# Host-side blocked layout for the MoE up-projection weights, and the DMA sources that stream expert weights

A Trainium2 kernel in raw Bass, reviewed for correctness before it was run.

## The reference

~~~python
import jax, jax.numpy as jnp
from jax import lax
import numpy as np
D_MODEL = 1024
BATCH = 1
SEQ = 256
DEPTH = 2
N_MEM = 256
BRANCH_WIDTH = 512
N_BRANCH = 3
MLA_HEADS = 8
MLA_NOPE = 64
MLA_ROPE = 32
MLA_QK = MLA_NOPE + MLA_ROPE
MLA_V = BRANCH_WIDTH // MLA_HEADS
Q_RANK = 384
KV_RANK = 256
ROPE_THETA = 10000.0
Q_BLOCK = 128
SG_CHUNK = 128
SG_GROUPS = 4
SG_WIDTH = BRANCH_WIDTH
X_HEADS = 4
X_HEAD_DIM = BRANCH_WIDTH // X_HEADS
D_FF = 2688
N_EXPERTS = 8
TOP_K = 2
D_FF_EXPERT = 3584
N_DENSE = (DEPTH + 1) // 2
N_MOE = DEPTH // 2
EPS = 1e-6
P_DQ = Q_RANK
P_DKV = KV_RANK
P_KR = MLA_ROPE
P_SG = 2 * SG_WIDTH
P_XQ = X_HEADS * X_HEAD_DIM
P_GATE = N_BRANCH * D_MODEL
P_TOTAL = P_DQ + P_DKV + P_KR + P_SG + P_XQ + P_GATE
SPLITS = [P_DQ, P_DQ + P_DKV, P_DQ + P_DKV + P_KR, P_DQ + P_DKV + P_KR + P_SG,
          P_DQ + P_DKV + P_KR + P_SG + P_XQ]
kernel_name = 'hybrid_mla_sgmlp_mem_moe_encoder'
def rmsnorm(x, g):
    xf = x.astype(jnp.float32)
    y = xf * lax.rsqrt(jnp.mean(xf * xf, axis=-1, keepdims=True) + EPS)
    return (y * g.astype(jnp.float32)).astype(x.dtype)
def rope(t, positions):
    r = t.shape[-1]
    inv_freq = 1.0 / (ROPE_THETA ** (jnp.arange(0, r, 2, dtype=jnp.float32) / r))
    ang = positions.astype(jnp.float32)[..., None] * inv_freq
    cos = jnp.cos(ang)[:, :, None, :]
    sin = jnp.sin(ang)[:, :, None, :]
    tf = t.astype(jnp.float32)
    t1, t2 = tf[..., : r // 2], tf[..., r // 2:]
    out = jnp.concatenate([t1 * cos - t2 * sin, t1 * sin + t2 * cos], axis=-1)
    return out.astype(t.dtype)
def mla_branch(c_q_raw, c_kv_raw, k_r_raw, positions, g_q, g_kv, w_uq, w_uk, w_uv):
    b, s, _ = c_q_raw.shape
    c_q = rmsnorm(c_q_raw, g_q)
    q = (c_q @ w_uq).reshape(b, s, MLA_HEADS, MLA_QK)
    q = jnp.concatenate([q[..., :MLA_NOPE], rope(q[..., MLA_NOPE:], positions)], axis=-1)
    q = q * (MLA_QK ** -0.5)
    c_kv = rmsnorm(c_kv_raw, g_kv)
    k_nope = (c_kv @ w_uk).reshape(b, s, MLA_HEADS, MLA_NOPE)
    v = (c_kv @ w_uv).reshape(b, s, MLA_HEADS, MLA_V)
    k_rope = rope(k_r_raw[:, :, None, :], positions)
    k = jnp.concatenate([k_nope, jnp.broadcast_to(k_rope, (b, s, MLA_HEADS, MLA_ROPE))], axis=-1)
    qb = q.reshape(b, s // Q_BLOCK, Q_BLOCK, MLA_HEADS, MLA_QK).transpose(1, 0, 2, 3, 4)
    def attend(q_blk):
        sc = jnp.einsum('bqhd,bkhd->bhqk', q_blk, k).astype(jnp.float32)
        pr = jax.nn.softmax(sc, axis=-1).astype(v.dtype)
        return jnp.einsum('bhqk,bkhd->bqhd', pr, v)
    o = lax.map(attend, qb)
    return o.transpose(1, 0, 2, 3, 4).reshape(b, s, MLA_HEADS * MLA_V)
def spatial_gating_branch(z, g_v, w_s, b_s):
    b, s, _ = z.shape
    z = jax.nn.gelu(z)
    u, v = z[..., :SG_WIDTH], z[..., SG_WIDTH:]
    v = rmsnorm(v, g_v)
    vc = v.reshape(b, s // SG_CHUNK, SG_CHUNK, SG_GROUPS, SG_WIDTH // SG_GROUPS)
    sg = jnp.einsum('gij,bnjgc->bnigc', w_s, vc) + b_s.T[None, None, :, :, None]
    return u * sg.reshape(b, s, SG_WIDTH)
def memory_branch(q_raw, mem_n, w_mkv):
    b, s, _ = q_raw.shape
    q = q_raw.reshape(b, s, X_HEADS, X_HEAD_DIM) * (X_HEAD_DIM ** -0.5)
    kv = mem_n @ w_mkv
    m = kv.shape[1]
    k = kv[..., :BRANCH_WIDTH].reshape(b, m, X_HEADS, X_HEAD_DIM)
    v = kv[..., BRANCH_WIDTH:].reshape(b, m, X_HEADS, X_HEAD_DIM)
    sc = jnp.einsum('bshd,bmhd->bhsm', q, k).astype(jnp.float32)
    pr = jax.nn.softmax(sc, axis=-1).astype(v.dtype)
    return jnp.einsum('bhsm,bmhd->bshd', pr, v).reshape(b, s, BRANCH_WIDTH)
def swiglu(h, w1, w3, w2):
    return (jax.nn.silu(h @ w1) * (h @ w3)) @ w2
def moe_swiglu(h, w_router, w1, w3, w2):
    logits = (h @ w_router).astype(jnp.float32)
    top_v, top_i = lax.top_k(logits, TOP_K)
    wts = jax.nn.softmax(top_v, axis=-1)
    combine = jnp.sum(jax.nn.one_hot(top_i, N_EXPERTS, dtype=jnp.float32) * wts[..., None], axis=-2)
    combine = combine.astype(h.dtype)
    out = jnp.zeros_like(h)
    for e in range(N_EXPERTS):
        out = out + combine[..., e:e + 1] * swiglu(h, w1[e], w3[e], w2[e])
    return out
def setup_inputs(seed: int = 0) -> dict:
    key = jax.random.key(seed)
    ks = iter(jax.random.split(key, 40))
    f32 = jnp.float32
    def nrm(shape, fan_in):
        return jax.random.normal(next(ks), shape, f32) * (fan_in ** -0.5)
    def gain(shape):
        return 1.0 + 0.02 * jax.random.normal(next(ks), shape, f32)
    x = jax.random.normal(next(ks), (BATCH, SEQ, D_MODEL), f32)
    mem = jax.random.normal(next(ks), (BATCH, N_MEM, D_MODEL), f32)
    positions = jnp.broadcast_to(jnp.arange(SEQ, dtype=jnp.int32), (BATCH, SEQ))
    return {
        'x': x,
        'mem': mem,
        'positions': positions,
        'g_mix': gain((DEPTH, D_MODEL)),
        'w_in': nrm((DEPTH, D_MODEL, P_TOTAL), D_MODEL),
        'g_q': gain((DEPTH, Q_RANK)),
        'g_kv': gain((DEPTH, KV_RANK)),
        'w_uq': nrm((DEPTH, Q_RANK, MLA_HEADS * MLA_QK), Q_RANK),
        'w_uk': nrm((DEPTH, KV_RANK, MLA_HEADS * MLA_NOPE), KV_RANK),
        'w_uv': nrm((DEPTH, KV_RANK, MLA_HEADS * MLA_V), KV_RANK),
        'g_sg': gain((DEPTH, SG_WIDTH)),
        'w_s': nrm((DEPTH, SG_GROUPS, SG_CHUNK, SG_CHUNK), SG_CHUNK),
        'b_s': gain((DEPTH, SG_GROUPS, SG_CHUNK)),
        'g_mem': gain((D_MODEL,)),
        'w_mkv': nrm((DEPTH, D_MODEL, 2 * BRANCH_WIDTH), D_MODEL),
        'w_br': nrm((DEPTH, N_BRANCH, BRANCH_WIDTH, D_MODEL), BRANCH_WIDTH),
        'b_gate': 0.02 * jax.random.normal(next(ks), (DEPTH, N_BRANCH, D_MODEL), f32),
        'w_out': nrm((DEPTH, D_MODEL, D_MODEL), D_MODEL),
        'g_ffn': gain((DEPTH, D_MODEL)),
        'dense_w1': nrm((N_DENSE, D_MODEL, D_FF), D_MODEL),
        'dense_w3': nrm((N_DENSE, D_MODEL, D_FF), D_MODEL),
        'dense_w2': nrm((N_DENSE, D_FF, D_MODEL), D_FF),
        'w_router': nrm((N_MOE, D_MODEL, N_EXPERTS), D_MODEL),
        'moe_w1': nrm((N_MOE, N_EXPERTS, D_MODEL, D_FF_EXPERT), D_MODEL),
        'moe_w3': nrm((N_MOE, N_EXPERTS, D_MODEL, D_FF_EXPERT), D_MODEL),
        'moe_w2': nrm((N_MOE, N_EXPERTS, D_FF_EXPERT, D_MODEL), D_FF_EXPERT),
        'g_final': gain((D_MODEL,)),
    }
def reference(x, mem, positions, g_mix, w_in, g_q, g_kv, w_uq, w_uk, w_uv, g_sg, w_s, b_s,
              g_mem, w_mkv, w_br, b_gate, w_out, g_ffn, dense_w1, dense_w3, dense_w2,
              w_router, moe_w1, moe_w3, moe_w2, g_final):
    b, s, d = x.shape
    mem_n = rmsnorm(mem, g_mem)
    for l in range(DEPTH):
        h = rmsnorm(x, g_mix[l])
        p = h @ w_in[l]
        c_q, c_kv, k_r, z_sg, q_x, gate_logits = jnp.split(p, SPLITS, axis=-1)
        y_a = mla_branch(c_q, c_kv, k_r, positions, g_q[l], g_kv[l], w_uq[l], w_uk[l], w_uv[l])
        y_b = spatial_gating_branch(z_sg, g_sg[l], w_s[l], b_s[l])
        y_c = memory_branch(q_x, mem_n, w_mkv[l])
        ys = jnp.stack([y_a, y_b, y_c], axis=2)
        yd = jnp.einsum('bsnw,nwd->bsnd', ys, w_br[l])
        gates = jax.nn.sigmoid(gate_logits.reshape(b, s, N_BRANCH, d) + b_gate[l])
        x = x + jnp.sum(gates * yd, axis=2) @ w_out[l]
        h = rmsnorm(x, g_ffn[l])
        if l % 2 == 0:
            j = l // 2
            x = x + swiglu(h, dense_w1[j], dense_w3[j], dense_w2[j])
        else:
            j = l // 2
            x = x + moe_swiglu(h, w_router[j], moe_w1[j], moe_w3[j], moe_w2[j])
    return rmsnorm(x, g_final)
_drawn_inputs = setup_inputs
def setup_inputs(seed=0):
    import zlib
    import numpy as np
    out = dict(_drawn_inputs(seed))
    spreads = {}
    factors = {'g_q': 6.596,
     'g_kv': 5.954,
     'g_sg': 9.946,
     'g_mem': 8.0,
     'b_gate': 4.501,
     'g_final': 7.881,
     'b_s': 7.286,
     'g_ffn': 3.768}
    for name, (base, spread) in spreads.items():
        noise = np.random.default_rng([zlib.crc32(name.encode()), seed]).standard_normal(out[name].shape)
        drawn = base * np.exp(spread * noise) if base else spread * noise
        out[name] = __import__('jax').numpy.asarray(drawn.astype(out[name].dtype))
    for name, factor in factors.items():
        out[name] = (out[name] * factor).astype(out[name].dtype)
    return out
~~~

## The kernel before

This version passed the check below.

Parts that the change does not touch are left out, as marked.

~~~python
import itertools
from contextlib import ExitStack
import numpy as np
import concourse.bass as bass
from concourse import mybir
F32 = mybir.dt.float32
F32R = mybir.dt.float32r
I32 = mybir.dt.int32
U32 = mybir.dt.uint32
ALU = mybir.AluOpType
ACT = mybir.ActivationFunctionType
AX_X = mybir.AxisListType.X
P = 128
CAP = 128
RAW = 7
MIX_RAW = 3
SPLIT = 3
EARLY = 4
SLOT = 2048
HALF = 512
EPS = 1e-6
TWO_PI = 6.283185307179586
# ... lines 23 to 108 left out
            turn[0] = 0
        else:
            take(("logT", l), bank=4)
            take(("logits", l), bank=5)
            take(("rank", l), bank=4)
            take(("most", l), bank=5)
            take(("rows0", l, 0), bank=7)
            take(("rows0", l, 1), bank=6)
            def expert_banks(phase):
                order = []
                if phase in ("head", "over"):
                    order += [("rows", 0, 7), ("rows", 1, 6)] if phase == "over" else []
                    order += [("e1", 0, 0), ("e3", 0, 1)]
                for b in range(1, nblk if phase != "head" else 0):
                    order += [("e1", b, 0), ("eT", b - 1, 2)]
                    if phase == "loop" and b == nblk - 1:
                        order += [("rows", 0, 7), ("rows", 1, 6)]
                    order.append(("e3", b, 1))
                    if b == 1:
                        order += [("ey", 0, 4), ("ey", 1, 5)]
                if phase == "loop":
                    order += [("e1", 0, 0), ("eT", nblk - 1, 2), ("e3", 0, 1)]
                elif phase != "head":
                    order += [("eT", nblk - 1, 2), ("selT", 0, 3)] + [("scatter", n, n) for n in range(4)]
                return order
            for phase, times in (("head", 1), ("loop", 7), ("last", 1), ("over", 8)):
                start = list(used)
                for kind, n, bank in expert_banks(phase):
                    used[bank] += 1
                    groups[phase, kind, n] = Group(bank, used[bank])
                for kind, n, bank in expert_banks(phase):
                    groups[phase, kind, n].per = used[bank] - start[bank]
                for bank in range(8):
                    used[bank] += (used[bank] - start[bank]) * (times - 1)
    return groups
PER_FILL = 18
def filled(i):
    return 1 + i // 8, i // 4 % 2, i % 4
def mixer_steps(heads, x_heads):
    steps = []
    fill = list(range(16))
    for i in range(x_heads + 2):
        if i < x_heads:
            steps.append(("ms", i))
        if i == 0:
            steps += [("k", 0), ("k", 1), ("v", 0), ("v", 1)]
        if 1 <= i <= x_heads:
            steps.append(("mpT", i - 1))
        if i >= 2:
            steps.append(("mo", i - 2))
        steps.append(("fill", fill.pop(0)))
    for n in range(2):
        for t in range(2):
            steps += [("qT", t, n), ("kT", t, n)]
    for i in range(heads + 2):
        if i < heads:
            steps.append(("as", i))
        if 1 <= i <= heads:
            steps.append(("apT", i - 1))
        if i >= 2:
            steps.append(("O", i - 2))
        steps.append(("fill", fill.pop(0)))
    assert not fill
    return steps
def build(nc, x, mem, positions, g_mix, w_in, g_q, g_kv, w_uq, w_uk, w_uv, g_sg, w_s, b_s, g_mem,
          w_mkv, w_br, b_gate, w_out, g_ffn, dense_w1, dense_w3, dense_w2, w_router, moe_w1, moe_w3,
          moe_w2, g_final, out):
    DEPTH, D, PT = w_in.shape
    SEQ = x.shape[1]
    QR, KVR = g_q.shape[1], g_kv.shape[1]
    SG = g_sg.shape[1]
    G = w_s.shape[1]
    NBR, BW = w_br.shape[1], w_br.shape[2]
    NOPE, ROPE, H, XH = 64, 32, 8, 4
    QK = NOPE + ROPE
    FD, FE, NE = dense_w1.shape[2], moe_w1.shape[3], moe_w1.shape[1]
    T, KD = SEQ // P, D // P
    KB = BW // P
    FCD, FCM = FD // P, FE // P
    BD, BM = 2, 4
    ND, NM = -(-FCD // BD), FCM // BM
    W = SLOT // KD
    assert T == 2 and KD == 8 and W == 256 and NM * BM == FCM and NM % 2 == 1
    C_KV, C_SG = QR, QR + KVR + ROPE
    C_XQ = C_SG + 2 * SG
    C_GATE = C_XQ + BW
    JOBS = NE * (-(-SEQ // CAP))
    QS, XS = QK ** -0.5, (BW // XH) ** -0.5
    steps = mixer_steps(H, XH)
    groups = plan_psum(DEPTH, H, XH, FCD, NM)
    with ExitStack() as ctx:
        def sb(name, shape, dt=F32):
            return ctx.enter_context(nc.sbuf_tensor(name, shape, dt))
        def sem(name):
            return ctx.enter_context(nc.semaphore(name))
        banks = [ctx.enter_context(nc.psum_tensor(f"bank{i}", [P, HALF], F32)) for i in range(8)]
        products = sem("products")
        bank_free = [sem(f"bank_free{i}") for i in range(8)]
        raw = sb("raw", [P, RAW, SLOT])
        whi = sb("whi", [P, SPLIT, SLOT], F32R)
        wlo = sb("wlo", [P, SPLIT, SLOT], F32R)
        x_sb = sb("x_sb", [P, T, D])
        hn = sb("hn", [P, T, D])
        hT = [sb(f"hT_{i}", [P, KD, SEQ], F32R) for i in ("hi", "lo")]
        mT = [sb(f"mT_{i}", [P, KD, SEQ], F32R) for i in ("hi", "lo")]
        yT = [sb(f"yT_{i}", [P, 2, KB, SEQ], F32R) for i in ("hi", "lo")]
        cqkv = sb("cqkv", [P, T, QR + KVR + ROPE])
        cT = sb("cT", [P, 5, SEQ])
        sgv = sb("sgv", [P, T * SG])
        qxT = sb("qxT", [P, XH, SEQ])
        mkT = sb("mkT", [P, XH, SEQ])
        mv = sb("mv", [P, T, BW])
        pbuf = sb("pbuf", [P, T * D])
        ident = sb("ident", [P, P])
        lower = sb("lower", [P, P])
        ones = sb("ones", [P, P])
        iota_e = sb("iota_e", [P, NE])
        n_vec = 2 * DEPTH * KD + DEPTH * (3 + 2 + G)
        cols = sb("cols", [P, n_vec + KD])
        inv_freq = sb("inv_freq", [P, ROPE // 2])
        pos_i = sb("pos_i", [P, T], I32)
        pos_f = sb("pos_f", [P, T])
        cos_t = sb("cos_t", [P, T, ROPE // 2])
        sin_t = sb("sin_t", [P, T, ROPE // 2])
        sumsq = sb("sumsq", [P, 12])
        rin = sb("rin", [P, 10])
        nr = sb("nr", [P, 2, 10])
        rmax = sb("rmax", [P, 2, T])
        nmax = sb("nmax", [P, 2, T])
        rsum = sb("rsum", [P, 2, T])
        rrec = sb("rrec", [P, 2, T])
        asum = sb("asum", [P, T, H])
        arec = sb("arec", [P, T, H])
        wrt = sb("wrt", [P, KD, NE])
        logits = sb("logits", [P, T, NE])
        top_v = sb("top_v", [P, T, 8])
        top_i = sb("top_i", [P, T, 8], U32)
        top_f = sb("top_f", [P, T, 8])
        gap = sb("gap", [P, 4, T])
        hot = sb("hot", [P, 2, T, NE])
        mask = sb("mask", [P, T, NE])
        iota_cap = sb("iota_cap", [P, CAP])
        comb = sb("comb", [P, T, NE])
        rank = sb("rank", [P, T, JOBS])
        cur = sb("cur", [P, 2, T])
        place = sb("place", [P, T, NE])
        spot = sb("spot", [P, 2, T, NE])
        slot_f = sb("slot_f", [P, 2, T])
        slot_i = sb("slot_i", [P, 2, T], I32)
        most = sb("most", [P, 2])
        more = sb("more", [P, 1], I32)
# ... lines 260 to 266 left out
        probT = pbuf[:, 2 * T * SEQ:].rearrange("p (n t s) -> p n t s", n=2, t=T)
        junk, pT_flat = pbuf[:, 0:2 * HALF], pbuf[:, 2 * HALF:]
        uT = junk.rearrange("p (g s) -> p g s", g=G)
        mixed = pT_flat.rearrange("p (t c) -> p t c", t=T)
# ... lines 271 to 281 left out
        gated_tmp = sgv[:, :].rearrange("p (t c) -> p t c", t=T)
        gate_rows = [cqkv[:, h, 0:HALF] for h in range(2)] + [pbuf[:, h * HALF:(h + 1) * HALF] for h in range(2)]
        vec_rows = sgv[0:n_vec, 0:P]
        gain_rows = cqkv[0:KD, 0, 0:P]
# ... lines 286 to 288 left out
        next_memT = [v[:, :, :, :].rearrange("p n k s -> p (n k) s") for v in yT]
        silu_m, g32_m = sgv[:, 0:HALF], sgv[:, HALF:]
        gated_m = [v[:, :, 0:2, :].rearrange("p n a s -> p n (a s)") for v in yT]
        hselT = [v[:, :, 2:4, :].rearrange("p n a s -> p n (a s)") for v in yT]
# ... lines 293 to 302 left out
        rows_by_slot = nc.dram_tensor("rows_by_slot", [JOBS, CAP, D], F32, kind="Internal").ap()
        y_by_slot = nc.dram_tensor("y_by_slot", [JOBS, CAP, D], F32, kind="Internal").ap()
# ... lines 305 to 357 left out
        zeros_made = sem("zeros_made")
        gain_row_in = sem("gain_row_in")
        rows_scaled = sem("rows_scaled")
        slots_known = sem("slots_known")
        dispatched = sem("dispatched")
        slots_moved = sem("slots_moved")
        picked_in = sem("picked_in")
        x_summed = sem("x_summed")
        ey_hi = sem("ey_hi")
        cur_ready = sem("cur_ready")
        sel_ready = sem("sel_ready")
        y_hi = sem("y_hi")
        y_final = sem("y_final")
        first_final = sem("first_final")
        row_inv = sem("row_inv")
        def rows(w, c0, c1, r0=0, r1=None):
            r1 = w.shape[0] if r1 is None else r1
            return w[r0:r1, c0:c1].rearrange("(k p) c -> p k c", p=P)
        pieces, nth_piece = [], {}
        turn = 0
        def piece(key, slots, *parts, split=True, slot=None):
            nonlocal turn
            n_split = sum(1 for p in pieces if p[3] is not None)
            if slot is None:
                slot = turn % slots
                turn += 1
            nth_piece[key] = len(pieces)
            pieces.append((key, slot, parts, n_split if split else None))
        for l in range(DEPTH):
            wi, hk = w_in[l], D // 2
            def mixer_piece(key, *parts, **how):
                piece(key, MIX_RAW, *parts, **how)
            for c in range(BW // P if l == 0 else 0):
                mixer_piece(("mk0", l, c), rows(w_mkv[l], c * P, (c + 1) * P), slot=c)
            for k in range(2):
                piece(("mv", l, k), RAW, rows(w_mkv[l], BW, 2 * BW, k * hk, (k + 1) * hk),
                      slot=None if l else (BW // P, 0)[k])
            turn = 1 if l == 0 else 0
            half_q = H * QK // 2
            for name, c0, c1 in (("cq", 0, C_KV), ("ckv", C_KV, C_SG), ("sv", C_SG + SG, C_XQ)):
                for k in range(2):
                    mixer_piece((name, l, k), rows(wi, c0, c1, k * hk, (k + 1) * hk))
            for name, c0 in (("su", C_SG), ("qx", C_XQ)):
                for n in range(2):
                    mixer_piece((name, l, n), rows(wi, c0 + n * W, c0 + (n + 1) * W))
            for n in range(2):
                mixer_piece(("uq", l, n), rows(w_uq[l], n * half_q, (n + 1) * half_q))
            mixer_piece(("ukv", l), rows(w_uk[l], 0, H * NOPE), rows(w_uv[l], 0, BW))
            for n in (1, 2, 0):
                for half in range(2):
                    c0 = C_GATE + n * D + half * HALF
                    for k in range(2):
                        mixer_piece(("gate", l, n, half, k), rows(wi, c0, c0 + HALF, k * hk, (k + 1) * hk))
                    mixer_piece(("br", l, n, half), rows(w_br[l, n], half * HALF, (half + 1) * HALF))
            for n in range(2):
                for k in range(2):
                    mixer_piece(("out", l, n, k), rows(w_out[l], n * HALF, (n + 1) * HALF, k * hk, (k + 1) * hk))
            turn = 0
            if l % 2 == 0:
                turn = MIX_RAW
                for n in range(2):
                    piece(("mk", l + 1, n), RAW, rows(w_mkv[l + 1], n * W, (n + 1) * W))
                j = l // 2
                for b in range(ND + 1):
                    if b < ND:
                        z = min((b + 1) * BD * P, FD)
                        for name, w in (("w1", dense_w1), ("w3", dense_w3)):
                            piece((name, l, b), RAW, rows(w[j], b * BD * P, z))
                    if b:
                        piece(("w2", l, b - 1), RAW,
                              rows(dense_w2[j], 0, D, (b - 1) * BD * P, min(b * BD * P, FD)))
        E0 = sum(1 for p in pieces if p[3] is not None)
        def e_source(kind, b, half, e, shift=0):
            if kind == "w2":
                r0 = (b * BM + half * BM // 2) * P
                src = moe_w2[0, shift:, :, :][e, r0:r0 + BM // 2 * P, :]
            else:
                w = moe_w1 if kind == "w1" else moe_w3
                src = w[0, shift:, :, :][e, half * D // 2:(half + 1) * D // 2, b * BM * P:(b + 1) * BM * P]
            return src.rearrange("(k p) c -> p k c", p=P)
        def half_pieces(*blocks):
            return [(kind, b, half) for kind, b in blocks for half in range(2)]
        head_items = half_pieces(("w1", 0), ("w3", 0))
        mid_items = [i for b in range(1, NM) for i in half_pieces(("w1", b), ("w3", b), ("w2", b - 1))]
        items = {"head": head_items, "loop": mid_items + head_items + half_pieces(("w2", NM - 1)),
                 "last": mid_items + half_pieces(("w2", NM - 1)),
                 "over": head_items + mid_items + half_pieces(("w2", NM - 1))}
        PER_E = len(items["loop"])
        HEAD = len(head_items)
        assert PER_E % RAW == 0 and PER_E % SPLIT == 0 and len(items["over"]) == PER_E
        at = {phase: {key: i for i, key in enumerate(order)} for phase, order in items.items()}
        first = {"head": 0, "loop": HEAD, "last": HEAD + PER_E * (NE - 1), "over": PER_E * NE}
        assert first["last"] + len(items["last"]) == first["over"]
        for n in range(HEAD + EARLY):
            key = items["head"][n] if n < HEAD else items["loop"][n - HEAD]
            piece(("e", DEPTH - 1, n), RAW, e_source(*key, 0))
        e_base = [16 * sum(len(p[2]) for p in pieces if p[1] == s and p[0][0] != "e") for s in range(RAW)]
        def times(phase, j):
            return PER_E * j if phase in ("loop", "over") else 0
        def raw_wait(eng, n):
            s = pieces[n][1]
            eng.wait_ge(raw_in[s], 16 * sum(len(p[2]) for p in pieces[:n + 1] if p[1] == s))
        def floats(n):
            return sum(src.shape[1] * src.shape[2] for src in pieces[n][2])
        marks = {}
        def stage(key):
            if key[0] == "mk0" or key[:2] == ("mv", 0):
                return None
            return key[1] - 1 if key[0] in ("mk", "mv") and key[1] else key[1]
        def norm_turn(i):
            return i + {2: 1, 3: -1}.get(i, 0)
        def reached(eng, name, j=0):
            count, per = marks[name]
            eng.wait_ge(products, count + per * j)
        def full(eng, name, j=0):
            reached(eng, name, j)
            return banks[groups[name].bank]
        def read(eng, name, j=0):
            g = groups[name]
            eng.wait_ge(bank_free[g.bank], g.use + g.per * j)
        def free(ins, name):
            ins.then_inc(bank_free[groups[name].bank], 1)
        def latent_gain(l, k):
            g = c_of["q"] + l * 3 + k if k < 3 else c_of["kv"] + l * 2 + k - 3
            return cols[:, g:g + 1]
        def routed_part(eng, n):
            name = ("nT", 3 * DEPTH - 1, n)
            b = full(eng, name)
            for c in range(2):
                k = 2 * n + c
                g = c_of["ffn"] + (DEPTH - 1) * KD + k
                src = b[:, c * SEQ:(c + 1) * SEQ]
                if n % 2:
                    ins = nc.vector.tensor_scalar(routed[:, k, :], src, cols[:, g:g + 1], None, ALU.mult)
                else:
                    ins = nc.scalar.activation(routed[:, k, :], src, ACT.Copy, scale=cols[:, g:g + 1])
            free(ins, name)
        def gate_row(n, half):
            return half if n else 2 + half
        def gate_row_count(l, n):
            return 16 * (2 * l + n) if n else 16 * (l + 1)
        N_SQ, n = [T], T
        for l in range(DEPTH):
            N_SQ += [n + 2 * T, n + 7 * T, None]
            n += 7 * T
        N_SQ[-1] = n + 2 * T
        split_order = [n for n, p in enumerate(pieces) if p[3] is not None]
        def nth_split(*key):
            return pieces[nth_piece[key]][3]
        def room(name, after=0):
            limit = marks[name][0] + after
            for m, n in enumerate(split_order):
                key, slot = pieces[n][:2]
                old = [("piece",) + pieces[split_order[m - SPLIT]][0]] if m >= SPLIT else []
                for q in range(n - 1, -1, -1):
# ... lines 513 to 528 left out
        FINAL = ((1, 0, HALF), (1, HALF, D))
        N_ZEROED = (JOBS - 1) + (JOBS - NE + 1)
        block = ctx.enter_context(nc.Block())
        N_CONST = 4
        @block.tensor
        def _(pe):
# ... lines 535 to 580 left out
            def transpose_rows(name, src, n):
                b = claim(name)
                for c in range(min(2, src.shape[2] // P - 2 * n)):
                    for t in range(T):
                        a = c * SEQ + t * P
# ... lines 586 to 612 left out
            for l in range(DEPTH):
# ... lines 614 to 620 left out
                def token_major(name, src, norm=None, then_norm=None):
                    bs = None
                    for k in range(2):
                        w = weight((name, l, k), KD // 2)
                        width = w[0].shape[2]
                        for t in range(T):
                            if k == 0:
# ... lines 628 to 865 left out
                if l % 2 == 0:
                    def up(b_):
                        w1 = weight(("w1", l, b_), KD)
                        last = min(BD, FCD - b_ * BD) - 1
                        for cc in range(last + 1):
                            name = ("up", l, b_ * BD + cc)
                            b = claim(name)
                            ins = acc3(b[:, 0:SEQ], lambda a, k: w1[a][:, k, tok(cc)], lambda a, k: hT[a][:, k, :],
                                       range(KD), True, True, None if b_ or cc else 3 * l + 2)
                            if cc == last:
                                mark(ins, ("piece", "w1", l, b_))
                            w3 = weight(("w3", l, b_), KD)
                            ins = acc3(b[:, SEQ:2 * SEQ], lambda a, k: w3[a][:, k, tok(cc)],
                                       lambda a, k: hT[a][:, k, :], range(KD), True, True)
                            mark(ins, name, *([("piece", "w3", l, b_)] if cc == last else []))
                    def down(b_):
# ... lines 882 to 884 left out
                        for t in range(T):
                            for n in range(2):
# ... lines 887 to 889 left out
                                ins = acc3(banks[4 + 2 * t + n][:, :], lambda a, c: gated_d[a][:, b_ % 2, c, tok(t)],
                                           lambda a, c: w2[a][:, c, n * HALF:(n + 1) * HALF], range(m),
                                           b_ == 0, b_ == ND - 1)
                                if b_ == ND - 1:
# ... lines 894 to 957 left out
            def up(phase, kind, b_, j, rows=None):
                name = {"w1": "e1", "w3": "e3"}[kind]
                b = claim((phase, name, b_), j)
                for half in range(2):
# ... lines 962 to 979 left out
            def hidden_T(phase, b_, j):
# ... lines 981 to 985 left out
                b = claim((phase, "eT", b_), j)
                for c in range(BM):
                    ins = nc.tensor.transpose(b[:, tok(c)], g32_m[:, tok(c)], ident[:, :])
                mark(ins, (phase, "eT", b_))
            def down(phase, b_, j, halves=(0, 1)):
                if 0 in halves:
                    read(pe, (phase, "eT", b_), j)
                for half in halves:
# ... lines 994 to 996 left out
                    for n in range(2):
                        if b_ == 0 and half == 0:
                            claim((phase, "ey", n), j)
                        for c in range(2):
                            for a, p in ((0, 0), (1, 0), (0, 1)):
                                ins = nc.tensor.matmul(banks[4 + n][:, :], gated_m[a][:, b_ % 2, tok(2 * half + c)],
                                                       w[p][:, c, n * HALF:(n + 1) * HALF],
                                                       start=(b_ + half + c + a + p == 0), stop=(last and c == 1 and p == 1))
                        if last and n == 0:
# ... lines 1006 to 1013 left out
            def blocks(phase, j):
                for b_ in range(1, NM):
                    up(phase, "w1", b_, j)
                    hidden_T(phase, b_ - 1, j)
                    if phase == "loop" and b_ == NM - 1:
# ... lines 1019 to 1035 left out
            def combine(phase, j):
# ... lines 1037 to 1041 left out
                for n in range(2):
                    read(pe, (phase, "ey", n), j)
                    for t in range(T):
                        b = claim((phase, "scatter", 2 * n + t), j)
                        for a in range(2):
                            ins = nc.tensor.matmul(b[:, :], selT[:, t, :], y_part[a][:, n * HALF:(n + 1) * HALF],
                                                   start=(a == 0), stop=(a == 1))
                        mark(ins, (phase, "scatter", 2 * n + t))
            up("head", "w1", 0, 0, lambda half: read(pe, ("rows0", l, half)))
            up("head", "w3", 0, 0)
            before, names = count, set(marks)
            with pe.Fori(0, NE - 1) as j:
                blocks("loop", j)
                up("loop", "w1", 0, j, lambda half: read(pe, ("loop", "rows", half), j))
                hidden_T("loop", NM - 1, j)
                up("loop", "w3", 0, j)
# ... lines 1058 to 1066 left out
            with pe.If(overflow > 0):
                before, names = count, set(marks)
                with pe.Fori(0, JOBS - NE) as j:
                    pe.wait_ge(slots_moved, 16 * j + 16 * (2 * NE - 1))
                    rows_T("over", j)
                    up("over", "w1", 0, j, lambda half: read(pe, ("over", "rows", half), j))
                    up("over", "w3", 0, j)
                    blocks("over", j)
# ... lines 1075 to 1079 left out
        def _(sp):
# ... lines 1081 to 1084 left out
            for i, empty in enumerate(empties):
                to_zero.setdefault((("w1", "w3")[i % 2], 0, 2 + i // 2 % (ND - 2)), []).append(empty)
            def wait_slot(slot, scratch):
                if slot in last_in:
# ... lines 1089 to 1097 left out
            for n, (key, slot, parts, n_split) in enumerate(pieces):
# ... lines 1099 to 1105 left out
                for src in parts:
                    chunks, width = src.shape[1], src.shape[2]
                    dst = raw[:, slot, offset:offset + chunks * width].rearrange("p (k c) -> p k c", k=chunks)
                    sp.dma_start(dst, src).then_inc(raw_in[slot], 16)
                    offset += chunks * width
                last_in[slot] = n
                for empty in to_zero.pop(key, []):
                    sp.wait_ge(zeros_made, 1)
                    sp.dma_start(empty.rearrange("s (r c) -> s r c", c=SEQ),
                                 zeros[:, :].unsqueeze(1).broadcast_to([P, D // SEQ, SEQ])).then_inc(zeroed, 16)
            def load_item(phase, i, j, e, shift):
                n = first[phase] + i
                slot = n % RAW
                sp.wait_ge(lo_ready, E0 + n - RAW + 1 + times(phase, j))
                src = e_source(*items[phase][i % len(items[phase])], e, shift)
                dst = raw[:, slot, :].rearrange("p (k c) -> p k c", k=src.shape[1])
                sp.dma_start(dst, src).then_inc(raw_in[slot], 16)
            with sp.Fori(0, NE - 1) as j:
# ... lines 1124 to 1144 left out
        def _(pool):
# ... lines 1146 to 1149 left out
            for name, v in (("mix", g_mix), ("ffn", g_ffn), ("q", g_q), ("kv", g_kv), ("sg", g_sg)):
                n = v.shape[0] * v.shape[1] // P
                pool.dma_start(vec_rows[c_of[name]:c_of[name] + n, :],
                               v.rearrange("l (k p) -> (l k) p", p=P)).then_inc(vecs_in, 16)
# ... lines 1154 to 1160 left out
            for i in range(ROPE // 2):
                f = np.float32(1.0) / np.power(np.float32(10000.0), np.float32(2 * i) / np.float32(ROPE))
                nc.gpsimd.memset(inv_freq[:, i:i + 1], float(f)).then_inc(pool_step, 1)
            pool.wait_ge(pool_step, 3)
# ... lines 1165 to 1168 left out
            def bring_gate_row(l, n, half):
                i = gate_row(n, half)
                pool.dma_start(gate_rows[i], b_gate[l, n, half * HALF:(half + 1) * HALF].partition_broadcast(P)).then_inc(
                    gate_row_in[i], 16)
            def bring_gate_rows(l):
# ... lines 1174 to 1205 left out
        def _(act):
# ... lines 1207 to 1230 left out
            def half_square(t, n):
                square(x_sb[:, t, n * HALF:(n + 1) * HALF], HALF, 6 + 2 * t + n)
            def norm_hi(i, dst, gain, parts=range(4)):
                for n in parts:
# ... lines 1235 to 1463 left out
            def combine(phase, j):
# ... lines 1465 to 1469 left out
                for n in range(2):
                    b = full(act, (phase, "ey", n), j)
                    nc.scalar.activation(y_part[0][:, n * HALF:(n + 1) * HALF], b[:, :], ACT.Copy).then_inc(ey_hi, 1)
            hi_parts(room(("head", "e1", 0)))
            e_silu("head", 0, 0)
            hi_parts(len(split_order))
            with act.Fori(0, NE - 1) as j:
# ... lines 1477 to 1487 left out
                for n in range(2):
                    b = full(act, ("loop", "ey", n), j)
                    free(nc.scalar.activation(y_slot[:, n * HALF:(n + 1) * HALF], b[:, :], ACT.Copy), ("loop", "ey", n))
                for n in range(2):
                    read(act, ("loop", "ey", n), j)
# ... lines 1493 to 1518 left out
        def _(dve):
# ... lines 1520 to 1525 left out
            V = nc.vector
# ... lines 1527 to 1584 left out
            MAGIC = 12582912.0
# ... lines 1586 to 1589 left out
            twice = ang[:, 0:1, :, :].broadcast_to([P, 2, T, ROPE // 2])
            for i, shift in enumerate((0.0, 0.25)):
                ins = V.tensor_scalar(k[:, i], ang[:, 0, :, :], 1.0 / TWO_PI, shift, ALU.mult, ALU.add)
            link(ins)
            link(V.tensor_scalar(k, k, MAGIC, None, ALU.add))
# ... lines 1595 to 1602 left out
            for l in range(DEPTH):
                if l:
                    lo_parts(room(("y", l - 1, 0)))
                    for n in range(2):
                        for t in range(T):
                            b = full(dve, ("y", l - 1, 2 * t + n))
                            xs = x_sb[:, t, n * HALF:(n + 1) * HALF]
                            free(V.tensor_tensor(xs, xs, b[:, :], ALU.add), ("y", l - 1, 2 * t + n))
                dve.wait_ge(x_in, 16)
# ... lines 1612 to 1701 left out
                def rotate(t, dst, src, heads):
                    h2 = ROPE // 2
                    tmp = sgv[:, :].rearrange("p (t n h r) -> p t n h r", t=T, n=4, h=H)[:, t, :, 0:heads, :]
                    shape = [P, heads, h2]
                    co = cos_t[:, t, :].unsqueeze(1).broadcast_to(shape)
                    si = sin_t[:, t, :].unsqueeze(1).broadcast_to(shape)
                    a, b_ = src[:, :, 0:h2], src[:, :, h2:ROPE]
                    V.tensor_tensor(tmp[:, 0], a, co, ALU.mult)
# ... lines 1710 to 1719 left out
                def gate_merge(n, half, t):
# ... lines 1721 to 1724 left out
                    b = full(dve, name)
                    total = hn[:, t, half * HALF:(half + 1) * HALF]
                    dst = total if n == 1 else gated_tmp[:, t, :]
                    free(V.scalar_tensor_tensor(out=dst, in0=sig[t], scalar=1.0, in1=b[:, :], op0=ALU.add,
# ... lines 1729 to 1824 left out
                for n in range(2):
                    for t in range(T):
# ... lines 1827 to 1830 left out
                        b = full(dve, ("out", l, t, n))
                        xs = x_sb[:, t, n * HALF:(n + 1) * HALF]
                        free(V.scalar_tensor_tensor(out=xs, in0=b[:, :], scalar=0.5, in1=xs, op0=ALU.mult,
                                                    op1=ALU.add), ("out", l, t, n))
# ... lines 1835 to 1971 left out
                        for t in range(T):
                            link(V.tensor_scalar(comb[:, t, :], hot[:, 0, t, :], gap[:, 3, t:t + 1], None, ALU.mult))
                            link(V.scalar_tensor_tensor(out=comb[:, t, :], in0=hot[:, 1, t, :], scalar=gap[:, 2, t:t + 1],
                                                        in1=comb[:, t, :], op0=ALU.mult, op1=ALU.add))
                        for p in range(JOBS // NE):
                            ins = V.tensor_scalar(rank[:, :, p * NE:(p + 1) * NE], rk, float(-p * CAP), None, ALU.add)
                        link(ins)
                        V.tensor_copy(cur[:, 0, :], rank[:, :, NE - 1]).then_inc(cur_ready, 1)
                        V.tensor_copy(cur[:, 1, :], comb[:, :, NE - 1]).then_inc(cur_ready, 1)
                        dve.wait_ge(cur_ready, 2)
                        select()
                    if phase == "last" and 2 <= b_ <= 5:
                        add_picked(b_ % T, (b_ - 2) // T)
            def combine(phase, j):
                hidden_lo(phase, NM - 1, j)
                e_lo(phase, len(items[phase]), j)
                for n in range(2):
                    b = full(dve, (phase, "ey", n), j)
                    dve.wait_ge(ey_hi, (2 if phase == "over" else 0) + n + 1 + 2 * j)
                    part = [v[:, n * HALF:(n + 1) * HALF] for v in y_part]
                    free(V.tensor_tensor(part[1], b[:, :], part[0].bitcast(F32), ALU.subtract), (phase, "ey", n))
                dve.wait_ge(x_summed, 2 * T)
                for n in range(2):
                    for t in range(T):
                        name = (phase, "scatter", 2 * n + t)
                        b = full(dve, name, j)
                        xs = x_sb[:, t, n * HALF:(n + 1) * HALF]
                        free(V.scalar_tensor_tensor(out=xs, in0=b[:, :], scalar=cur[:, 1, t:t + 1], in1=xs,
                                                    op0=ALU.mult, op1=ALU.add), name)
            lo_parts(room(("head", "e3", 0)))
            hidden("head", 0, 0)
            lo_parts(len(split_order))
            with dve.Fori(0, NE - 1) as j:
                n_done = EARLY
                blocks("loop", j)
                e_lo("loop", e_room("loop", "e1", 0), j)
                hidden_lo("loop", NM - 1, j)
                e_lo("loop", e_room("loop", "e3", 0), j)
                hidden("loop", 0, j)
                e_lo("loop", PER_E + EARLY, j)
            n_done = EARLY
            dve.wait_ge(flag_ready, 1)
            overflow = dve.value_load(more[0:1, 0:1], min_val=0, max_val=1)
            blocks("last", 0)
            combine("last", 0)
            with dve.If(overflow > 0):
                dve.wait_ge(squares, N_SQ[-1])
                with dve.Fori(0, JOBS - NE) as j:
                    reached(dve, "over", j)
                    for n in range(4):
                        read(dve, ("over", "scatter", n), j - 1)
                    for a, src in ((0, rank[:, :, bass.ds(j + NE, 1)]), (1, comb[:, :, bass.ds(j, 1)])):
                        V.tensor_copy(cur[:, a, :], src.rearrange("p t o -> p (t o)")).then_inc(cur_ready, 1)
                    dve.wait_ge(cur_ready, 2 * j + 4)
                    select()
                    rows_lo("over", j)
                    n_done = 0
                    e_lo("over", e_room("over", "e1", 0), j)
                    e_lo("over", e_room("over", "e3", 0), j)
                    hidden("over", 0, j)
                    blocks("over", j)
                    combine("over", j)
                dve.wait_ge(squares, N_SQ[-1] + 2 * T)
            dve.wait_ge(gf_in, 16)
            for n in range(2):
                read(dve, ("last", "scatter", 2 * n))
            V.tensor_tensor(hn[:, 0, :], x_sb[:, 0, :], gf_row, ALU.mult).then_inc(row_inv, 1)
            row_scales(-1)
            V.tensor_copy(nr[:, 1, 6:8], rin[:, 6:8]).then_inc(row_inv, 1)
            for t, c0, c1 in FINAL:
                V.scalar_tensor_tensor(out=hn[:, t, c0:c1], in0=x_sb[:, t, c0:c1], scalar=rin[:, 6 + t:7 + t],
                                       in1=gf_row[:, c0:c1], op0=ALU.mult, op1=ALU.mult).then_inc(y_final, 1)
_INS = ['x', 'mem', 'positions', 'g_mix', 'w_in', 'g_q', 'g_kv', 'w_uq', 'w_uk', 'w_uv', 'g_sg', 'w_s',
        'b_s', 'g_mem', 'w_mkv', 'w_br', 'b_gate', 'w_out', 'g_ffn', 'dense_w1', 'dense_w3', 'dense_w2',
        'w_router', 'moe_w1', 'moe_w3', 'moe_w2', 'g_final']
def kernel(**inputs):
    from concourse import bacc
    from concourse.bass_utils import run_bass_kernel_spmd
    nc = bacc.Bacc("TRN2", target_bir_lowering=False, num_devices=1)
    arrays, args = {}, []
    for name in _INS:
        a = np.ascontiguousarray(inputs[name])
        arrays[f"in_{name}"] = a
        args.append(nc.dram_tensor(f"in_{name}", a.shape, mybir.dt.from_np(a.dtype), kind="ExternalInput").ap())
    args.append(nc.dram_tensor("out", inputs["x"].shape, F32, kind="ExternalOutput").ap())
    build(nc, *args)
    return run_bass_kernel_spmd(nc, [arrays], core_ids=[0]).results[0]["out"]
~~~

## The change

The two MoE up-projection tensors are re-laid on the host into blocks, one block for each expert, hidden block and half of D. Each 1 MiB load then reads DRAM in contiguous runs of 1024 floats instead of 512. `up_blocks` does the permutation and `e_source` indexes the blocks directly. The bytes that land in each `raw` slot are meant to keep their order, so the matmuls, hi/lo splits and semaphores stay as they were. `FE` and `NE` are now read from `moe_w2`, whose shape does not change.

~~~diff
--- before.py
+++ after.py
@@ -180,9 +180,9 @@
     G = w_s.shape[1]
     NBR, BW = w_br.shape[1], w_br.shape[2]
     NOPE, ROPE, H, XH = 64, 32, 8, 4
     QK = NOPE + ROPE
-    FD, FE, NE = dense_w1.shape[2], moe_w1.shape[3], moe_w1.shape[1]
+    FD, FE, NE = dense_w1.shape[2], moe_w2.shape[2], moe_w2.shape[1]
     T, KD = SEQ // P, D // P
     KB = BW // P
     FCD, FCM = FD // P, FE // P
     BD, BM = 2, 4
@@ -429,13 +429,12 @@
         E0 = sum(1 for p in pieces if p[3] is not None)
         def e_source(kind, b, half, e, shift=0):
             if kind == "w2":
                 r0 = (b * BM + half * BM // 2) * P
-                src = moe_w2[0, shift:, :, :][e, r0:r0 + BM // 2 * P, :]
-            else:
-                w = moe_w1 if kind == "w1" else moe_w3
-                src = w[0, shift:, :, :][e, half * D // 2:(half + 1) * D // 2, b * BM * P:(b + 1) * BM * P]
-            return src.rearrange("(k p) c -> p k c", p=P)
+                src = moe_w2[0, :, :, :][e, r0:r0 + BM // 2 * P, :]
+                return src.rearrange("(k p) c -> p k c", p=P)
+            w = moe_w1 if kind == "w1" else moe_w3
+            return w[0, :, b, half, :, :, :][e, :, :, :].rearrange("k p c -> p k c")
         def half_pieces(*blocks):
             return [(kind, b, half) for kind, b in blocks for half in range(2)]
         head_items = half_pieces(("w1", 0), ("w3", 0))
         mid_items = [i for b in range(1, NM) for i in half_pieces(("w1", b), ("w3", b), ("w2", b - 1))]
@@ -2043,15 +2042,20 @@
                                        in1=gf_row[:, c0:c1], op0=ALU.mult, op1=ALU.mult).then_inc(y_final, 1)
 _INS = ['x', 'mem', 'positions', 'g_mix', 'w_in', 'g_q', 'g_kv', 'w_uq', 'w_uk', 'w_uv', 'g_sg', 'w_s',
         'b_s', 'g_mem', 'w_mkv', 'w_br', 'b_gate', 'w_out', 'g_ffn', 'dense_w1', 'dense_w3', 'dense_w2',
         'w_router', 'moe_w1', 'moe_w3', 'moe_w2', 'g_final']
+def up_blocks(w):
+    layers, experts, d, ff = w.shape
+    w = w.reshape(layers, experts, 2, 2, 2, P, ff // HALF, HALF)
+    return w.transpose(0, 1, 6, 2, 3, 5, 4, 7).reshape(layers, experts, ff // HALF, 2, 2, P, 2 * HALF)
 def kernel(**inputs):
     from concourse import bacc
     from concourse.bass_utils import run_bass_kernel_spmd
     nc = bacc.Bacc("TRN2", target_bir_lowering=False, num_devices=1)
     arrays, args = {}, []
     for name in _INS:
-        a = np.ascontiguousarray(inputs[name])
+        a = np.asarray(inputs[name])
+        a = np.ascontiguousarray(up_blocks(a) if name in ("moe_w1", "moe_w3") else a)
         arrays[f"in_{name}"] = a
         args.append(nc.dram_tensor(f"in_{name}", a.shape, mybir.dt.from_np(a.dtype), kind="ExternalInput").ap())
     args.append(nc.dram_tensor("out", inputs["x"].shape, F32, kind="ExternalOutput").ap())
     build(nc, *args)
~~~

## The check

The check is the build for the chip, then a run in the instruction-level simulator with its race detector on. The run must end, and the outputs must be finite and agree with the reference within bounds. The ways it can end:

A. it passes
B. a data race: two accesses to the same memory (SBUF, PSUM or DRAM) that nothing orders, a PSUM bank conflict among them
C. a semaphore race: a wait that different increments can meet, or an increment or clear that is not ordered with a wait and can change what the wait sees
D. deadlock or hang: instructions wait on each other for ever, whether the build finds the cycle, the simulator stops, or the run times out
E. NaN or inf turns up in an output or on the way
F. wrong values: finite, but they differ from the reference by more than the check allows
G. a read of memory that was never written or still holds another tile's data, or an access out of bounds
H. the build refuses the kernel: no space, an operand or instruction that the hardware rules do not allow, or a check of the builder such as low-precision accumulation
I. the chip stops the program with an error

## The review, before the run

**Host permutation.** `w.reshape(layers, experts, 2, 2, 2, P, ff // HALF, HALF)` splits row d into (half, ko, ki, p), and 2·2·2·128 = 1024. `transpose(0, 1, 6, 2, 3, 5, 4, 7)` gives (L, E, b, half, ko, p, ki, c), and the last two axes fold to 1024. So `src[p, ko, ki*512+c]` is W[half·512 + ko·256 + ki·128 + p, b·512 + c]. With k = 2·ko + ki this lands at `raw[p, slot, k*512 + c]`, exactly the old position. Safe.

**Shapes at the consumers.** The source is now [128, 2, 1024] instead of [128, 4, 512]. Both load sites view the destination with `k=src.shape[1]` or `chunks, width`. `floats(n)` is still 2048, so the slot is filled exactly. Safe.

**Dimensions.** `moe_w2.shape[2]` is 3584 and `moe_w2.shape[1]` is 8, so FCM = 28, NM = 7 and the asserts hold. Safe.

**DMA legality.** There is no cast, the last dimension is contiguous, and the partition is dim 0 on the SBUF side. The run grows from 2 KiB to 4 KiB. The Trainium skill's "DMA: Bandwidth & Descriptors" page says one descriptor moves one contiguous run of the last dim, so there are fewer descriptors. Safe.

**Semaphores and reuse of `raw`.** There is still one DMA per item, one `then_inc(raw_in[slot], 16)` and the same `lo_ready` wait. PER_E = 36 + 4 + 2 = 42, divisible by RAW = 7 and SPLIT = 3. `first["last"]` is 4 + 42·7 = 298, and 298 + 38 = 336 = `first["over"]`. No wait, PSUM claim or ordering changes. No race or hang follows from this edit.

**Bounds.** Dropping an offset can only lower the expert index. Every read stays inside the tensors.

**Which expert is loaded (least trust).** The old code took `moe_w2[0, shift:, :, :][e, ...]` and `w[0, shift:, :, :][e, ...]`, so the expert was e + shift. The new lines are `moe_w2[0, :, :, :][e, ...]` and `w[0, :, b, half, :, :, :][e, :, :, :]`. `shift` is still a parameter of `e_source`, and `load_item` still passes it: `src = e_source(*items[phase][i % len(items[phase])], e, shift)`. Nothing reads it now. The diff touches neither `load_item` nor its calls.

The schedule needs an expert offset. The head loads HEAD + EARLY = 8 items: block 0 for expert 0, then loop items 0 to 3. Trip j of the loop therefore loads items 4 to 45. Items 36 to 39 are `head_items`, block 0 of w1 and w3 for expert j + 1. Items 42 to 45 wrap through `i % len(...)` to the next trip's block-1 w1 and w3, also for expert j + 1. Items 4 to 35, 40 and 41 belong to expert j.

The call lines are not shown. `shift` is a required argument of `load_item`, and the loop needs two experts from one register `j`, so e = j with shift 1 is the natural reading. With the offset ignored, those eight transfers per trip fetch expert j again.

Experts 1 to 7 would then run hidden blocks 0 and 1 with the previous expert's w1 and w3 against their own w2. That is 1024 of 3584 hidden units. Treating weights as independent, the error is about sqrt(2·2/7) ≈ 0.76 of the expert's output norm. If the last phase also names expert 7 through `shift`, more of it is wrong. The values stay finite, and no detector objects to reading the wrong rows of an input. Only the comparison can see it.

The change is safe only if every call passes shift 0 and puts the whole index in `e`. That would make the parameter dead in the earlier version too, and nothing shown supports it.

**Numerics otherwise.** The hi/lo split and accumulation order are unchanged.

Chances: A 9%, B 1%, C 1%, D 1%, E 1%, F 83%, G 1%, H 3%, I 0%.

Forecast: F.

## The result

The version gave wrong values.

~~~text
output 0 (1, 256, 1024): relative error 3.817e-01 (under 2e-2 is asked for); farthest at (0, 190, 990): -8.923102378845215 for 6.1972832679748535
~~~

## The repair

A later version passed the same check. Against the failing version:

~~~diff
--- before.py
+++ after.py
@@ -424,22 +424,22 @@
                         for name, w in (("w1", dense_w1), ("w3", dense_w3)):
                             piece((name, l, b), RAW, rows(w[j], b * BD * P, z))
                     if b:
                         piece(("w2", l, b - 1), RAW,
                               rows(dense_w2[j], 0, D, (b - 1) * BD * P, min(b * BD * P, FD)))
         E0 = sum(1 for p in pieces if p[3] is not None)
         def e_source(kind, b, half, e, shift=0):
             if kind == "w2":
                 r0 = (b * BM + half * BM // 2) * P
-                src = moe_w2[0, :, :, :][e, r0:r0 + BM // 2 * P, :]
+                src = moe_w2[0, shift:, :, :][e, r0:r0 + BM // 2 * P, :]
                 return src.rearrange("(k p) c -> p k c", p=P)
             w = moe_w1 if kind == "w1" else moe_w3
-            return w[0, :, b, half, :, :, :][e, :, :, :].rearrange("k p c -> p k c")
+            return w[0, shift:, b, half, :, :, :][e, :, :, :].rearrange("k p c -> p k c")
         def half_pieces(*blocks):
             return [(kind, b, half) for kind, b in blocks for half in range(2)]
         head_items = half_pieces(("w1", 0), ("w3", 0))
         mid_items = [i for b in range(1, NM) for i in half_pieces(("w1", b), ("w3", b), ("w2", b - 1))]
         items = {"head": head_items, "loop": mid_items + head_items + half_pieces(("w2", NM - 1)),
                  "last": mid_items + half_pieces(("w2", NM - 1)),
                  "over": head_items + mid_items + half_pieces(("w2", NM - 1))}
         PER_E = len(items["loop"])
         HEAD = len(head_items)
~~~

## Why

**The fault.** The change rewrote `e_source` and stopped reading one of its parameters. Before, both branches sliced the expert axis with the offset: `moe_w2[0, shift:, :, :][e, ...]` and `w[0, shift:, :, :][e, ...]`, so expert e + shift was read. After, the sources are `moe_w2[0, :, :, :][e, r0:r0 + BM // 2 * P, :]` and `w[0, :, b, half, :, :, :][e, :, :, :]`. `shift` stays in the signature, and `load_item` still passes it, but nothing reads it. Every call with a nonzero shift fetches too low an expert.

**Where the offset is needed.** With NM = 7, `mid_items` holds 6 × 6 = 36 entries, and a loop trip adds 4 head items and 2 last w2 items, so PER_E is 42. The pieces loaded before the loop are the 4 head items and loop items 0 to 3, all for expert 0. For the stream to stay 4 ahead, trip j loads items 4 to 45. Items 36 to 39 are block 0 of w1 and w3 for expert j + 1. Items 42 to 45 wrap by `i % len(items[phase])` to block 1 of w1 and w3, also for expert j + 1.

With the offset ignored, those eight transfers bring expert j's blocks again. Experts 1 to 7 then compute hidden units 0 to 1023 of 3584 with the previous expert's up-projections and multiply them by their own w2.

**Why only the comparison sees it.** Each wrong transfer has the right size, goes to the right slot and raises `raw_in` by 16. The bytes are real weights inside the input tensor. No wait, bank or address check is broken, and the values stay finite. The tool reports a relative error of 3.817e-01 against 2e-2, with one element at -8.92 where 6.20 was due.

**The repair.** It puts `shift:` back on the expert axis in both branches and changes nothing else. With shift 0 the repaired lines would name the same bytes as the failing ones. As the result changed, some call passes a nonzero shift. This is a cure: the right rows are read again, and no check is loosened.

`up_blocks`, its use in `kernel`, the new sources of FE and NE, and the blocked DRAM source all remain in the passing version, so they are not at fault.

**What is not settled.** The calls of `load_item` stand in lines left out, so the shift values and the eight transfers are inferred from the schedule. The two repaired lines were not run apart. By the count above, no w2 item in the loop belongs to the next expert, so the w1/w3 line must matter there. Whether the w2 line does depends on how the last and overflow phases call. The size of the error was not derived from the inputs.

## On a chip

It would do the same harm on a chip: the DMAs would fetch valid rows of the wrong expert, and the output would be finite and wrong with no error raised. This rests on the code, since the fault lies in the source addresses that the kernel builds; no chip run is shown.

## The review in hindsight

The review was right in letter and cause. The deciding step was to note that "Nothing reads it now" of `shift`, then to ask whether the schedule needs an offset. Counting the 8 items loaded ahead against PER_E = 42 showed that each loop trip must fetch blocks for two experts from one register `j`.

It also closed the host permutation by index arithmetic, and the passing repair keeps that permutation unchanged. The remaining doubt, that every call might pass shift 0, was named openly; the repair rules it out.

The estimate of 0.76 is for one expert's output, and it cannot be set directly beside the tool's 0.3817, which is for the final output after the residual sum and the last norm.

## What to carry to other kernels

When an address helper is rewritten for a new layout, check that each of its parameters is still read in every branch; one that callers pass and the body ignores may be a changed address. In a stream that prefetches across a loop trip, count the items to see which transfers belong to the next trip's expert or tile, and confirm that their source carries that offset. A DMA from the wrong rows of a valid input keeps its size, slot and semaphore count, so here only the comparison with the reference reported it.
